# A change to a kernel

A Trainium2 kernel in raw Bass. Each change is traced through the code before it is run; then its result is given, and at the end why.

## The inputs

From the reference program:

~~~python
D_MODEL = 1024
BATCH = 1
SEQ = 256
DEPTH = 1
DEC_BATCH = 1
DEC_SEQ = 64
PAST_LEN = 512
CHUNK = 64
HEAD_DIM = 64
MIX_DIM = D_MODEL
ATT_DIM = MIX_DIM // 2
N_HEADS = ATT_DIM // HEAD_DIM
N_KV_HEADS = max(1, N_HEADS // 4)
Q_PER_KV = N_HEADS // N_KV_HEADS
KV_DIM = N_KV_HEADS * HEAD_DIM
CONV_DIM = MIX_DIM - ATT_DIM
CONV_W = 3
WINDOW = 128
WIN_CHUNKS = WINDOW // CHUNK
IN_DIM = ATT_DIM + 2 * KV_DIM + 3 * CONV_DIM
SPLITS = (ATT_DIM, ATT_DIM + KV_DIM, ATT_DIM + 2 * KV_DIM,
          ATT_DIM + 2 * KV_DIM + CONV_DIM, ATT_DIM + 2 * KV_DIM + 2 * CONV_DIM)
N_EXPERTS = 32
TOP_K = 4
D_FF = D_MODEL
SWIGLU_LIMIT = 7.0
SWIGLU_ALPHA = 1.702
ROW_BLOCK = 128
EPS = 1e-6
NEG = -1e30
kernel_name = 'hybrid_swa_sink_shortconv_moe_stream_step'
_drawn_inputs = setup_inputs
def setup_inputs(seed: int = 0) -> dict:
    key = jax.random.key(seed)
    ks = jax.random.split(key, 19)
    win_cache = min(WINDOW, PAST_LEN)
    def nrm(k, shape, scale=1.0):
        return jax.random.normal(k, shape, jnp.float32) * scale
    return {
        'x_prompt': nrm(ks[0], (BATCH, SEQ, D_MODEL)),
        'x_sample': nrm(ks[1], (DEC_BATCH, DEC_SEQ, D_MODEL)),
        'cache_k': nrm(ks[2], (DEPTH, DEC_BATCH, win_cache, N_KV_HEADS, HEAD_DIM)),
        'cache_v': nrm(ks[3], (DEPTH, DEC_BATCH, win_cache, N_KV_HEADS, HEAD_DIM)),
        'state_conv': nrm(ks[4], (DEPTH, DEC_BATCH, CONV_W - 1, CONV_DIM)),
        'norm1_g': 1.0 + nrm(ks[5], (DEPTH, D_MODEL), 0.1),
        'w_in': nrm(ks[6], (DEPTH, D_MODEL, IN_DIM), D_MODEL ** -0.5),
        'q_norm_g': 1.0 + nrm(ks[7], (DEPTH, HEAD_DIM), 0.1),
        'k_norm_g': 1.0 + nrm(ks[8], (DEPTH, HEAD_DIM), 0.1),
        'sinks': nrm(ks[9], (DEPTH, N_HEADS), 1.0),
        'conv_w': nrm(ks[10], (DEPTH, CONV_W, CONV_DIM), CONV_W ** -0.5),
        'w_out': nrm(ks[11], (DEPTH, MIX_DIM, D_MODEL), MIX_DIM ** -0.5),
        'norm2_g': 1.0 + nrm(ks[12], (DEPTH, D_MODEL), 0.1),
        'w_router': nrm(ks[13], (DEPTH, D_MODEL, N_EXPERTS), D_MODEL ** -0.5),
        'b_router': nrm(ks[14], (DEPTH, N_EXPERTS), 0.01),
        'w_gu': nrm(ks[15], (DEPTH, N_EXPERTS, D_MODEL, 2 * D_FF), D_MODEL ** -0.5),
        'b_gu': nrm(ks[16], (DEPTH, N_EXPERTS, 2 * D_FF), 0.01),
        'w_down': nrm(ks[17], (DEPTH, N_EXPERTS, D_FF, D_MODEL), D_FF ** -0.5),
        'b_down': nrm(ks[18], (DEPTH, N_EXPERTS, D_MODEL), 0.01),
    }
def setup_inputs(seed=0):
    import zlib
    import numpy as np
    out = dict(_drawn_inputs(seed))
    spreads = {}
    factors = {'q_norm_g': 2.719, 'sinks': 8.0, 'b_gu': 8.0, 'b_down': 8.0}
    for name, (base, spread) in spreads.items():
        noise = np.random.default_rng([zlib.crc32(name.encode()), seed]).standard_normal(out[name].shape)
        drawn = base * np.exp(spread * noise) if base else spread * noise
        out[name] = __import__('jax').numpy.asarray(drawn.astype(out[name].dtype))
    for name, factor in factors.items():
        out[name] = (out[name] * factor).astype(out[name].dtype)
    return out
~~~

## The kernel

This version passes the check below. Parts that the changes do not touch are left out, as marked.

~~~python
import itertools
from contextlib import ExitStack
import concourse.bass as bass
from concourse import mybir
ALU = mybir.AluOpType
ACT = mybir.ActivationFunctionType
AX = mybir.AxisListType
F32 = mybir.dt.float32
F32R = mybir.dt.float32r
I32 = mybir.dt.int32
P = 128
CHUNK = 64
HEAD_DIM = 64
TOP_K = 4
# ... lines 15 to 17 left out
CAP = 64
NO_LOGIT = 3.0e38
def hybrid_layer_kernel(nc, x_prompt, x_sample, cache_k, cache_v, state_conv, norm1_g, w_in, q_norm_g,
# ... lines 21 to 23 left out
    SEQ, D = x_prompt.shape[1:]
    DEC = x_sample.shape[1]
# ... lines 26 to 32 left out
    WIN = cache_k.shape[2]
    NE = w_router.shape[2]
    FF = w_down.shape[2]
    KT = D // P
    FT = FF // P
    CT = CONV // P
    TOK = SEQ + DEC
    NT = 3
    TT = [(0, P), (P, P), (2 * P, DEC)]
    HALF = D // 2
# ... lines 43 to 47 left out
    PAIRS = NE // 2
    ROUNDS = -(-TOK // CAP)
    FLAT = 2 * FF
    GUC, DNC = KT, FT * D // FLAT
    CH = GUC + DNC
    FPC = FLAT // D
    RING = 17
# ... lines 55 to 58 left out
    with ctx:
        def sb(name, shape, dt=F32):
            return ctx.enter_context(nc.sbuf_tensor(name, shape, dt))
# ... lines 62 to 75 left out
        def sem(name):
            return ctx.enter_context(nc.semaphore(name))
        ps = ctx.enter_context(nc.psum_tensor("ps", [P, 8, 512], F32))
# ... lines 79 to 97 left out
        xT = [work_region.put(f"xT{b}", KT, 2 * CAP) for b in range(2)]
# ... lines 99 to 128 left out
        ident = sb("ident", [P, P])
        ones = sb("ones", [P, P])
        before = sb("before", [P, P])
# ... lines 132 to 139 left out
        b_rt = sb("b_rt", [P, NE])
        g2 = sb("g2", [P, KT])
        b_guT = sb("b_guT", [P, 2 * FT, NE])
        x = sb("x", [P, NT, D])
        hn = sb("hn", [P, NT, D])
        ckT = sb("ckT", [P, P])
        qk_room = qk_sq[:, :, :].rearrange("p a t -> p (a t)")
        probs = qk_room[:, 0:4 * 256].rearrange("p (b k) -> p b k", b=4)
        cv = qk_room[:, 4 * 256:4 * 256 + UW - (CW - 1)]
        u_out = probsT[0:CW - 1, :, :]
        smx = sb("smx", [P, 8, 4])
# ... lines 151 to 157 stand in the diff
        gates = sb("gates", [P, NT, NE])
        gsum = sb("gsum", [P, NT])
        rank = sb("rank", [P, NT, NE])
        counts = sb("counts", [P, NE], I32)
        most = sb("most", [P, 1])
        most_i = sb("most_i", [P, 1], I32)
        gate_row = sb("gate_row", [P, 1])
        x_in = [sem(f"x_in{t}") for t in range(2)]
        wqkv_in, wch_in, wb_in, wo_in = sem("wqkv_in"), sem("wch_in"), sem("wb_in"), sem("wo_in")
        first_marked = sem("first_marked")
        b_down_in, sink_in, router_in = sem("b_down_in"), sem("sink_in"), sem("router_in")
        vec_in, bias_in, ck_in, cv_in = (sem(n) for n in ("vec_in", "bias_in", "ck_in", "cv_in"))
        chunk_in = [sem(f"chunk_in{q}") for q in range(RING)]
        chunk_used = sem("chunk_used")
        kv_stored = sem("kv_stored")
        y_stored = sem("y_stored")
        zeroed, consts, eps_set, heads_set = sem("zeroed"), sem("consts"), sem("eps_set"), sem("heads_set")
        router_set, conv_pad = sem("router_set"), sem("conv_pad")
        x_sumsq, x_std, x_rstd, x_scaled = (sem(n) for n in ("x_sumsq", "x_std", "x_rstd", "x_scaled"))
        vec_turned, vec_ready = sem("vec_turned"), sem("vec_ready")
        bias_turned, bias_ready = sem("bias_turned"), sem("bias_ready")
        x_turned, xnT_ready = sem("x_turned"), sem("xnT_ready")
        qk_done, qk_squared, head_ss, head_std, head_rstd, qk_ready = (sem(n) for n in (
            "qk_done", "qk_squared", "head_ss", "head_std", "head_rstd", "qk_ready"))
        v_done, v_ready = sem("v_done"), sem("v_ready")
        u_kept, conv_stored, wo_used = sem("u_kept"), sem("conv_stored"), sem("wo_used")
        bch_done, c_copied, u_ready, cv_step, conv_mixed = (sem(n) for n in (
            "bch_done", "c_copied", "u_ready", "cv_step", "conv_mixed"))
        sink_set, scores_done, smx_step, smx_neg, exp_done, probs_ready = (sem(n) for n in (
            "sink_set", "scores_done", "smx_step", "smx_neg", "exp_done", "probs_ready"))
        probs_turned, probsT_ready, att_done, att_mixed = (sem(n) for n in (
            "probs_turned", "probsT_ready", "att_done", "att_mixed"))
        k_turned, k_out_ready, u_turned, u_out_ready = (sem(n) for n in (
            "k_turned", "k_out_ready", "u_turned", "u_out_ready"))
        out_done, h_ready, h_sumsq, h_std, h_rstd, hn_ready = (sem(n) for n in (
            "out_done", "h_ready", "h_sumsq", "h_std", "h_rstd", "hn_ready"))
        h_turned, hT_ready, logits_done = sem("h_turned"), sem("hT_ready"), sem("logits_done")
        fold_set, parts_done, parts_copied = sem("fold_set"), sem("parts_done"), sem("parts_copied")
        router_scaled, counted = sem("router_scaled"), sem("counted")
        route, top_ready, gexp_done, sel_ready, ranked, rank_ready = (sem(n) for n in (
            "route", "top_ready", "gexp_done", "sel_ready", "ranked", "rank_ready"))
        counts_ready = sem("counts_ready")
        rows_moved, round_set = sem("rows_moved"), sem("round_set")
        gates_turned, gatesT_ready = sem("gates_turned"), sem("gatesT_ready")
# ... lines 202 to 207 stand in the diff
        g_copied, u_copied, gu_turned = sem("g_copied"), sem("u_copied"), sem("gu_turned")
        g_biased, g_ready, u_biased, u_clipped, sig_ready, gs_ready, he_ready = (sem(n) for n in (
            "g_biased", "g_ready", "u_biased", "u_clipped", "sig_ready", "gs_ready", "he_ready"))
        yh_ready, yl_ready = sem("yh_ready"), sem("yl_ready")
        scattered, last_but_one, added, y_ready = (sem(n) for n in ("scattered", "last_but_one", "added", "y_ready"))
# ... lines 213 to 233 left out
        def gu_banks(j):
            return ps[:, 0:4, :] if j == 0 else ps[:, 4:8, :]
        def by_feature(banks):
            return banks.rearrange("p a n -> p (a n)").rearrange("p (a f c) -> p a f c", a=2, c=2 * CAP)
        def gathered_banks(j):
            first = 4 if j < 2 else 2
            return ps[:, first:first + 2, :].rearrange("p a n -> p (a n)").rearrange("p (k c) -> p k c", c=2 * CAP)
        Y = ps[:, 2:4, :]
        OT = ps[:, 1, :]
        GT = ps[0:NE, 7, 0:NT * P]
# ... lines 244 to 250 stand in the diff
        for j in range(PAIRS + 1):
            for pair, chunks in ((j, range(GUC)), (j - 1, range(GUC, CH))):
# ... lines 253 to 272 stand in the diff
        def key_window(c):
            if c == SAMPLE:
                return 0, WIN + DEC
            first = max(0, c - WIN // CHUNK)
            return (first % 2) * CHUNK, (c + 1 - first) * CHUNK
        def features(part, f):
# ... lines 279 to 288 stand in the diff
            with eng.If(top > CAP):
                n_reg = eng.alloc_register("n_block_" + str(eng.engine).split(".")[-1])
                eng.reg_mov(n_reg, 1)
                if at_start:
                    at_start()
                with eng.Fori(1, ROUNDS) as q:
                    if each_round:
                        each_round(q)
                    with eng.Fori(0, NE) as e:
                        have = eng.value_load(counts[0:1, bass.ds(e, 1)], min_val=0, max_val=TOK)
                        with eng.If(have > q * CAP):
# ... lines 300 to 306 left out
        def _(sp):
# ... lines 308 to 311 left out
            sp.dma_start(x[:, 0:2, :], x_prompt.rearrange("b (t p) d -> p (b t) d", p=P)).then_inc(x_in[0], 16)
            sp.dma_start(x[0:DEC, 2, :], x_sample[0]).then_inc(x_in[1], 16)
            sp.dma_start(w_qkv[:, :, :], in_dram[:, :, 0:QKV]).then_inc(wqkv_in, 16)
            sp.wait_ge(bias_in, 16)
            sp.wait_ge(sink_in, 16)
            sp.dma_start(w_chc[:, :, :], in_dram[:, :, QKV + CONV:IN_DIM]).then_inc(wch_in, 16)
            sp.dma_start(w_b[:, :, :], in_dram[:, :, QKV:QKV + CONV]).then_inc(wb_in, 16)
# ... lines 319 to 324 left out
            for first, many in LOADS:
                for n in range(first, first + many):
                    if n == FREE_SLOTS:
                        sp.wait_ge(v_done, 1)
                    if n == QKV_SLOTS:
                        sp.wait_ge(bch_done, 3 * CT)
                    if BCH_SLOTS <= n < BCH_SLOTS + MIX // 2 - 1:
                        sp.wait_ge(wo_used, n - BCH_SLOTS + 1)
                    if n == BCH_SLOTS + MIX // 2 - 1:
                        sp.wait_ge(out_done, 2 * NT)
                        sp.wait_ge(u_kept, 2)
# ... lines 336 to 353 stand in the diff
                sp.dma_start(out_rows, x[:, 0:2, :]).then_inc(y_stored, 16)
                sp.dma_start(y_sample[0], x[0:DEC, 2, :]).then_inc(y_stored, 16)
                sp.wait_ge(y_stored, 16 * 6)
            def again(n, e):
                sp.wait_ge(chunk_used, n * CH + ALL - CH)
                for c in range(0, CH, 2):
                    load(e, c, 2, c)
            further_rounds(sp, again, at_end=store_again)
            sp.wait_ge(y_stored, 16 * 4)
            sp.wait_ge(kv_stored, 6 * 16)
            sp.wait_ge(conv_stored, 2 * 16)
        @block.gpsimd
        def _(pool):
            pool.memset(ident[:, :], 0.0).then_inc(zeroed, 1)
# ... lines 368 to 377 left out
            pool.memset(hn[DEC:P, NT - 1, :], 0.0).then_inc(hn_padded, 1)
            pool.memset(x[DEC:P, NT - 1, :], 0.0).then_inc(x_padded, 1)
# ... lines 380 to 382 left out
            pool.dma_start(rows_of(new_k_sample)[0:roll, :], ck_nat[DEC:WIN, :]).then_inc(kv_stored, 16)
            pool.wait_ge(cv_in, 16)
            pool.dma_start(rows_of(new_v_sample)[0:roll, :], cv_nat[DEC:WIN, :]).then_inc(kv_stored, 16)
# ... lines 386 to 389 left out
            pool.dma_start(b_rt[:, :], b_router.to_broadcast([P, NE])).then_inc(router_in, 16)
            pool.dma_start(rows_of(new_v_prompt), v_nat[:, 1, :]).then_inc(kv_stored, 16)
            pool.dma_start(rows_of(new_v_sample)[roll:WIN, :], v_nat[0:DEC, 2, :]).then_inc(kv_stored, 16)
            pool.wait_ge(k_out_ready, 2)
            pool.dma_start(rows_of(new_k_prompt), k_out[:, 0, :]).then_inc(kv_stored, 16)
            pool.dma_start(rows_of(new_k_sample)[roll:WIN, :], k_out[0:DEC, 1, :]).then_inc(kv_stored, 16)
# ... lines 396 to 401 left out
        def _(pe):
            mm = nc.tensor.matmul
# ... lines 404 to 559 left out
            def turn_h(t, out, tiles=range(KT)):
                _, n = TT[t]
# ... lines 562 to 564 left out
            def logit_parts(t):
                _, n = TT[t]
# ... lines 567 to 572 left out
            def logits(t):
                _, n = TT[t]
                pe.wait_ge(parts_copied, NTH_TILE.index(t) + 1)
                mm(LG[t][0:n, :], lg_parts[:, 0:n], fold[:, :], start=True, stop=True).then_inc(logits_done, 1)
            def ranks_first():
# ... lines 578 to 581 left out
                for t in (0, 2):
                    mm(RK_LAST[:, 0, :], ones[:, :], sel[:, t, :], start=(t == 0), stop=False, skip_group_check=True)
            def ranks_last():
                pe.wait_ge(sel_ready, NT)
                mm(RK_LAST[:, 0, :], before[:, :], sel[:, 1, :], start=False, stop=True, skip_group_check=True
                   ).then_inc(ranked, 1)
                for t in range(NT):
                    last = mm(COUNTS, ones[:, :], sel[:, t, :], start=(t == 0), stop=(t == NT - 1),
                              skip_group_check=True)
                last.then_inc(counted, 1)
            def gather(j, half, tiles=range(NT), experts=2, some=slice(None)):
# ... lines 593 to 599 stand in the diff
            pe.wait_ge(att_mixed, NCH)
            pe.wait_ge(conv_mixed, CT)
            project_out(0, 0)
            project_out(0, 1)
# ... lines 604 to 620 left out
            logits(2)
            pe.wait_ge(h_ready, 5)
            turn_h(1, TURNED_HALF[0], range(KT // 2))
            project_out(1, 1, range(MIX // 2, MIX - 1))
            ranks_first()
            project_out(1, 1, range(MIX - 1, MIX))
            pe.wait_ge(first_marked, 1)
            pe.wait_ge(hn_padded, 1)
            pe.wait_ge(hn_ready, 2)
# ... lines 630 to 645 stand in the diff
                for s in range(2):
                    for j in range(CT):
                        last = nc.tensor.transpose(ps[0:CW - 1, 6 + s, j * P:(j + 1) * P], u_last[:, s, j, :],
                                                   ident[:, :])
                last.then_inc(u_turned, 1)
            def turn_gates():
                pe.wait_ge(rank_ready, 1)
                for t in range(NT):
                    last = nc.tensor.transpose(GT[:, t * P:(t + 1) * P], gates[:, t, :], ident[:, :])
                last.then_inc(gates_turned, 1)
            def gate_up(j, k):
                first, second = NTH[(2 * j, k)], NTH[(2 * j + 1, k)]
# ... lines 658 to 665 left out
                even.then_inc(chunk_used, 1)
                odd.then_inc(chunk_used, 1)
            def down(j, m, hid=he, out=Y):
                first, second = NTH[(2 * j, GUC + m)], NTH[(2 * j + 1, GUC + m)]
# ... lines 670 to 679 left out
                even.then_inc(chunk_used, 1)
                odd.then_inc(chunk_used, 1)
            def turn_gu(told, banks):
                for part, copied in enumerate((g_copied, u_copied)):
                    pe.wait_ge(copied, told)
                    for f in range(FT):
                        last = nc.tensor.transpose(by_feature(banks)[:, part, f, :], gu_sb[:, features(part, f)],
                                                   ident[:, :])
                    last.then_inc(gu_turned, 1)
# ... lines 689 to 694 left out
            def scatter(j, u):
                t, half = u // 2, u % 2
                cols = slice(half * HALF, (half + 1) * HALF)
                for y in (y_hi, y_lo):
                    last = mm(ps[:, half, :], ohT[:, t * P:(t + 1) * P], y[:, cols],
                              start=(y is y_hi), stop=(y is y_lo and j != BIASED), skip_group_check=True)
                if j == BIASED:
                    last = mm(ps[:, half, :], gatesT[:, t * P:(t + 1) * P], b_dn[:, cols], start=False, stop=True,
                              skip_group_check=True)
                last.then_inc(scattered, 1)
            def keep_left():
                pe.wait_ge(added, 2 * NT * (PAIRS - 2))
                pe.wait_ge(u_biased, PAIRS)
                pe.wait_ge(x_padded, 1)
                for t in range(NT):
# ... lines 710 to 732 stand in the diff
                            pe.wait_ge(yl_ready, j - 1)
                            if j - 2 == BIASED:
                                pe.wait_ge(gatesT_ready, 1)
                                pe.wait_ge(b_down_in, 16)
                        else:
                            pe.wait_ge(added, 2 * NT * (j - 2) + k - 1)
                        scatter(j - 2, k - 1)
                        scatter(j - 2, k)
                    if k in (3, 5) and j + 1 < PAIRS:
# ... lines 742 to 745 left out
                        gather(j + 1, (k - 3) // 2).then_inc(gathered, 1)
# ... lines 747 to 749 left out
                if j + 1 < PAIRS:
                    pe.wait_ge(xT_front, j + 2)
                    pe.wait_ge(xT_back, j + 2)
                else:
                    pe.wait_ge(yl_ready, j - 1)
                for m in range(DNC):
# ... lines 756 to 758 left out
                    if m == 0:
                        turn_gu(j + 1, gu_banks(j))
                        if j == 1:
                            pe.wait_ge(u_biased, 1)
                        else:
                            pe.wait_ge(added, 2 * NT * (j - 1))
                        turn_oh(j)
            L = PAIRS - 1
# ... lines 767 to 778 stand in the diff
                    if a == FPC - 1:
                        pe.wait_ge(last_in, 32)
                    for half in range(2):
                        f = FT - FPC + a
                        cols = slice(a * D + half * HALF, a * D + (half + 1) * HALF)
                        even = mm(Y_LAST[0:CAP, half, :], he_last[:, f, 0:CAP], ring[:, first % RING, cols],
                                  start=False, stop=(f == FT - 1))
                        odd = mm(Y_LAST[CAP:P, half, :], he_last[:, f, CAP:P], ring[:, second % RING, cols],
                                 start=False, stop=(f == FT - 1))
                        if a == FPC - 1:
                            even.then_inc((front_down, chunk_used)[half], 1)
                            odd.then_inc((front_down, chunk_used)[half], 1)
            pe.wait_ge(he_ready, PAIRS)
            pe.wait_ge(u_biased, PAIRS)
            for m in range(DNC - 1):
                down(L, m, he_last, Y_LAST)
                if m == 0:
                    pe.wait_ge(ohT_ready, L)
                    turn_oh(PAIRS)
                else:
# ... lines 799 to 804 stand in the diff
            down_last()
            for half in range(2):
                pe.wait_ge((front_yh, yh_ready)[half], (1, PAIRS)[half])
# ... lines 808 to 814 stand in the diff
                for half in range(2):
                    gather(PAIRS, half, experts=1).then_inc(gathered, 1)
                turn_oh(n + PAIRS)
                pe.wait_ge(xT_front, n + PAIRS)
                pe.wait_ge(xT_back, n + PAIRS)
                GU = gu_banks(PAIRS)
                for k in range(GUC):
                    pe.wait_ge(chunk_in[k // 2 * 2], n * 16 + 16 * N_LANDED[k // 2 * 2])
                    for c in range(FLAT // 512):
                        last = mm(GU[0:CAP, c, :], xT[0][:, k, 0:CAP], ring[:, k, c * 512:(c + 1) * 512],
                                  start=(k == 0), stop=(k == KT - 1))
                    last.then_inc(chunk_used, 1)
                turn_gu(n + PAIRS, GU)
                pe.wait_ge(he_ready, n + PAIRS)
                for m in range(DNC):
                    pe.wait_ge(chunk_in[GUC + m // 2 * 2], n * 16 + 16 * N_LANDED[GUC + m // 2 * 2])
# ... lines 831 to 836 left out
                    last.then_inc(chunk_used, 1)
                pe.wait_ge(ohT_ready, n + PAIRS)
                pe.wait_ge(yl_ready, n + PAIRS)
                for u in range(2 * NT):
                    t, half = u // 2, u % 2
                    if u >= 2:
                        pe.wait_ge(added, n * 2 * NT + ADDED_LATE + u - 1)
# ... lines 844 to 846 left out
                    last.then_inc(scattered, 1)
            further_rounds(pe, again)
        @block.scalar
        def _(act):
            A = nc.scalar.activation
            rows = vec_rows
            act.dma_start(rows[V_G1:V_G1 + KT, :], norm1_g.rearrange("l (k p) -> (l k) p", p=P)).then_inc(vec_in, 16)
            act.dma_start(rows[V_CONV:V_CONV + CW * CT, :],
                           conv_w.rearrange("l w (c p) -> (l w c) p", p=P)).then_inc(vec_in, 16)
            for g in range(2):
                half = slice(g * HEAD_DIM, (g + 1) * HEAD_DIM)
                act.dma_start(rows[V_QG:V_QG + 1, half], q_norm_g).then_inc(vec_in, 16)
                act.dma_start(rows[V_KG:V_KG + 1, half], k_norm_g).then_inc(vec_in, 16)
            act.dma_start(rows[V_STATE:V_G2, :],
                           state_conv.rearrange("l b r (c p) -> (l b r c) p", p=P)).then_inc(vec_in, 16)
            act.dma_start(rows[V_G2:NV, :], norm2_g.rearrange("l (k p) -> (l k) p", p=P)).then_inc(vec_in, 16)
            act.dma_start(ck_nat[:, :], cache_k[0, 0].rearrange("t h d -> t (h d)")).then_inc(ck_in, 16)
            act.dma_start(cv_nat[:, :], cache_v[0, 0].rearrange("t h d -> t (h d)")).then_inc(cv_in, 16)
            act.dma_start(sink_row[:, :], sinks.to_broadcast([P, NH])).then_inc(sink_in, 16)
# ... lines 866 to 889 left out
            nc.scalar.copy(v_nat[:, 0:2, :].rearrange("p t n -> p (t n)"), ps[:, V_BANK, 0:2 * P]).then_inc(v_ready, 1)
            nc.scalar.copy(v_nat[0:DEC, 2, :], ps[0:DEC, V_BANK, 2 * P:3 * P]).then_inc(v_ready, 1)
            root_head(QT)
            def exps(c):
                off, n = key_window(c)
                act.wait_ge(smx_neg, 2 * (c + 1))
                for b in range(4):
                    A(probs[:, b, off:off + n], SC[:, b, off:off + n], ACT.Exp, bias=smx[:, 2, b:b + 1],
                      scale=HEAD_DIM ** -0.5, accum_out=smx[:, 4, b:b + 1]).then_inc(exp_done, 1)
                A(smx[:, 5, :], smx[:, 3, :], ACT.Exp).then_inc(exp_done, 1)
# ... lines 900 to 909 left out
            for n in range(3 * CT):
                if n % 3 == 0:
# ... lines 912 to 914 left out
                    nc.scalar.copy(c_sb[:, :], ps[:, BCH_BANK[0], 0:TOK]).then_inc(c_copied, 1)
# ... lines 916 to 920 left out
                elif n == 1:
                    act.wait_ge(k_turned, 1)
                    nc.scalar.copy(k_out[:, 0, :], KO[:, 0, :]).then_inc(k_out_ready, 1)
                    nc.scalar.copy(k_out[0:DEC, 1, :], KO[0:DEC, 1, :]).then_inc(k_out_ready, 1)
            act.wait_ge(u_ready, CT)
            for s, at in enumerate((SEQ, UW - (CW - 1))):
                nc.scalar.copy(u_last[:, s, :, :], uT[:, :, at:at + CW - 1]).then_inc(u_kept, 1)
            def square_h(t):
                _, n = TT[t]
# ... lines 930 to 933 left out
                A(junk_h[0:n, :], x[0:n, t, :], ACT.Square, accum_out=st[0:n, 0, t:t + 1]).then_inc(h_sumsq, 1)
            def root_h(t):
                _, n = TT[t]
                act.wait_ge(h_sumsq, NTH_TILE.index(t) + 1)
                A(st[0:n, 1, t:t + 1], st[0:n, 0, t:t + 1], ACT.Sqrt, bias=eps[0:n, :], scale=1.0 / D
                  ).then_inc(h_std, 1)
# ... lines 940 to 946 stand in the diff
                act.wait_ge(parts_done, 4 * (nth + 1))
                if nth:
                    act.wait_ge(logits_done, nth)
                nc.scalar.copy(lg_parts[:, 0:n], LG_PARTS[t][:, 0:n]).then_inc(parts_copied, 1)
            square_h(0)
            act.wait_ge(h_turned, 1)
            nc.scalar.copy(hT[:, :, :], TURNED).then_inc(hT_ready, 1)
# ... lines 954 to 959 left out
            nc.scalar.copy(hT_short[:, :, :], TURNED_SHORT).then_inc(hT_ready, 1)
# ... lines 961 to 963 left out
            nc.scalar.copy(hT[:, 0:KT // 2, :], TURNED_HALF[0]).then_inc(hT_ready, 1)
# ... lines 965 to 968 left out
            def exp_gates():
                act.wait_ge(top_ready, NT)
                for t, (_, n) in enumerate(TT):
                    A(gates[0:n, t, :], lg[0:n, t, :], ACT.Exp, bias=neg_top[0:n, t:t + 1]).then_inc(gexp_done, 1)
            def copy_g(banks):
                nc.scalar.copy(gu_sb[:, 0:FF], banks[:, 0:2, :].rearrange("p a n -> p (a n)")).then_inc(g_copied, 1)
            def sigmoid(told, j):
                act.wait_ge(g_ready, told)
                A(xT[j % 2][:, :, :], ge[:, :, :], ACT.Sigmoid, scale=ALPHA).then_inc(sig_ready, 1)
# ... lines 978 to 982 left out
            for j in range(PAIRS):
                if j == 0:
                    act.wait_ge(gates_turned, 1)
                    nc.scalar.copy(gatesT[:, :], GT).then_inc(gatesT_ready, 1)
                    act.wait_ge(u_turned, 1)
                    for s in range(2):
                        nc.scalar.copy(u_out[:, s, :], ps[0:CW - 1, 6 + s, :]).then_inc(u_out_ready, 1)
                if j >= 1:
                    sigmoid(j, j - 1)
                if j >= 2:
                    act.wait_ge(chunk_used, used_up_to(2 * j - 3, CH - 1))
                    act.wait_ge(scattered, 2 * NT * (j - 2))
                    scale_y(j - 1, Y)
                act.wait_ge(chunk_used, used_up_to(2 * j + 1, GUC - 1))
# ... lines 997 to 1000 left out
            act.wait_ge(chunk_used, used_up_to(NE - 3, CH - 1))
            act.wait_ge(scattered, 2 * NT * (PAIRS - 2))
# ... lines 1003 to 1006 left out
            A(y_hi[:, 0:HALF], Y_LAST[:, 0, :], ACT.Copy, scale=gate_row[:, 0:1]).then_inc(front_yh, 1)
            act.wait_ge(chunk_used, ALL)
            A(y_hi[:, HALF:D], Y_LAST[:, 1, :], ACT.Copy, scale=gate_row[:, 0:1]).then_inc(yh_ready, 1)
            for t, (_, n) in enumerate(TT):
                act.wait_ge(scattered, 2 * NT * (PAIRS - 2) + t + 1)
                nc.scalar.copy(x[0:n, t, 0:HALF], ps[0:n, LAST_BANK[2 * t], :]).then_inc(front_added, 1)
# ... lines 1013 to 1020 stand in the diff
                copy_g(gu_banks(PAIRS))
                sigmoid(n + PAIRS, PAIRS)
                act.wait_ge(chunk_used, n * CH + ALL)
# ... lines 1024 to 1026 left out
        def _(dve):
# ... lines 1028 to 1032 left out
            for g in range(2):
                half = slice(g * HEAD_DIM, (g + 1) * HEAD_DIM)
                V.memset(head_ones[half, half], 1.0).then_inc(heads_set, 1)
            for q in range(P // NE):
                part = slice(q * NE, (q + 1) * NE)
# ... lines 1038 to 1044 stand in the diff
                V.reciprocal(st[0:n, 2, t:t + 1], st[0:n, 1, t:t + 1]).then_inc(x_rstd, 1)
                dve.wait_ge(x_rstd, t + 1)
                V.tensor_scalar(hn[0:n, t, :], x[0:n, t, :], st[0:n, 2, t:t + 1], None, ALU.mult
                                ).then_inc(x_scaled, 1)
# ... lines 1049 to 1052 left out
            for t, (t0, n) in enumerate(TT):
# ... lines 1054 to 1062 left out
            for i in range(1 + QT):
# ... lines 1064 to 1066 left out
                if i == 0:
                    V.scalar_tensor_tensor(out=kT[:, :], in0=ps[:, QK_BANK[i], 0:TOK], scalar=vec[:, V_KG:V_KG + 1],
                                           in1=qk_sq[:, i, :], op0=ALU.mult, op1=ALU.mult).then_inc(qk_ready, 1)
# ... lines 1070 to 1084 left out
            def softmax(c):
# ... lines 1086 to 1092 left out
                V.scalar_tensor_tensor(out=smx[:, 1, :], in0=smx[:, 0, :], scalar=HEAD_DIM ** -0.5, in1=sink[:, :],
                                       op0=ALU.mult, op1=ALU.max).then_inc(smx_step, 1)
                dve.wait_ge(smx_step, S + 2)
                V.tensor_scalar(smx[:, 2, :], smx[:, 1, :], -1.0, None, ALU.mult).then_inc(smx_neg, 1)
# ... lines 1097 to 1104 left out
            def convolve(j):
# ... lines 1106 to 1120 left out
                V.tensor_scalar(cv[:, :], uT[:, j, 0:W], tap(0), None, ALU.mult).then_inc(cv_step, 1)
                dve.wait_ge(cv_step, 3 * j + 2)
                V.scalar_tensor_tensor(out=cv[:, :], in0=uT[:, j, 1:1 + W], scalar=tap(1), in1=cv[:, :],
                                       op0=ALU.mult, op1=ALU.add).then_inc(cv_step, 1)
                dve.wait_ge(cv_step, 3 * j + 3)
                V.scalar_tensor_tensor(out=cv[:, :], in0=uT[:, j, 2:2 + W], scalar=tap(2), in1=cv[:, :],
                                       op0=ALU.mult, op1=ALU.add).then_inc(rows_moved, 1)
# ... lines 1128 to 1146 left out
            def add_h(t, half):
                _, n = TT[t]
# ... lines 1149 to 1152 left out
            def invert_h(t):
                _, n = TT[t]
                dve.wait_ge(h_std, NTH_TILE.index(t) + 1)
                V.reciprocal(st[0:n, 2, t:t + 1], st[0:n, 1, t:t + 1]).then_inc(h_rstd, 1)
            n_route = [0]
            def then(ins):
                n_route[0] += 1
                ins.then_inc(route, 1)
                dve.wait_ge(route, n_route[0])
            def choose(t):
                _, n = TT[t]
                nth = NTH_TILE.index(t)
                dve.wait_ge(logits_done, nth + 1)
                dve.wait_ge(h_rstd, nth + 1)
# ... lines 1167 to 1174 stand in the diff
            def rank_tiles(tiles, src, told):
                dve.wait_ge(ranked, told)
                then(V.scalar_tensor_tensor(out=rank[:, tiles, :], in0=src, scalar=1.0, in1=sel[:, tiles, :],
                                            op0=ALU.add, op1=ALU.mult))
                n = len(range(NT)[tiles])
# ... lines 1180 to 1186 stand in the diff
            add_h(0, 0)
            add_h(0, 1)
            add_h(2, 0)
            add_h(2, 1)
# ... lines 1191 to 1195 left out
            rank_tiles(slice(0, NT, 2), RK[:, :, :], 1).then_inc(first_marked, 1)
            add_h(1, 1)
            dve.wait_ge(h_turned, 4)
            V.tensor_copy(hT[:, KT // 2:KT, :], TURNED_HALF[1]).then_inc(hT_ready, 1)
            invert_h(1)
            choose(1)
            rank_tiles(slice(1, 2), RK_LAST[:, :, :], 2).then_inc(oh_ready, 1)
# ... lines 1203 to 1221 left out
            def mark_gates(told, e, experts=2):
                V.tensor_tensor(
                    ohg[:, :, 0:experts, :],
                    row_ids[:, :].unsqueeze(1).unsqueeze(1).to_broadcast([P, NT, experts, CAP]),
                    rank[:, :, bass.ds(e, experts)].unsqueeze(3).to_broadcast([P, NT, experts, CAP]), ALU.is_equal
                    ).then_inc(ohg_step, 1)
                dve.wait_ge(ohg_step, told)
                V.tensor_tensor(ohg[:, :, 0:experts, :], ohg[:, :, 0:experts, :],
                                gates[:, :, bass.ds(e, experts)].unsqueeze(3).to_broadcast([P, NT, experts, CAP]),
                                ALU.mult).then_inc(ohg_ready, 1)
            def split_ohT(told, to):
# ... lines 1233 to 1245 stand in the diff
                each = 2 * CAP // experts
                def biased(part, to):
                    to_e = to[:, :, :].rearrange("p f (s c) -> p f s c", c=each)
                    bias = b_guT[:, part * FT:(part + 1) * FT, bass.ds(e, experts)].unsqueeze(3)
                    return V.tensor_tensor(to_e,
                                           by_feature(banks)[:, part, :, :].rearrange("p f (s c) -> p f s c", c=each),
                                           bias.to_broadcast([P, FT, experts, each]), ALU.add)
# ... lines 1253 to 1260 left out
            def hidden(told, j, to=he):
                sg = xT[j % 2]
                dve.wait_ge(sig_ready, told)
                V.tensor_tensor(sg[:, :, :], ge[:, :, :], sg[:, :, :], ALU.mult).then_inc(gs_ready, 1)
                dve.wait_ge(u_clipped, told)
                dve.wait_ge(gs_ready, told)
                V.scalar_tensor_tensor(out=to[:, :, :], in0=ue[:, :, :], scalar=1.0, in1=sg[:, :, :],
                                       op0=ALU.add, op1=ALU.mult).then_inc(he_ready, 1)
            def split_yl(told, rows):
                dve.wait_ge(yh_ready, told)
                V.scalar_tensor_tensor(out=y_lo[:, :], in0=rows.rearrange("p a n -> p (a n)"),
                                       scalar=gate_row[:, 0:1], in1=y_hi[:, :],
                                       op0=ALU.mult, op1=ALU.subtract).then_inc(yl_ready, 1)
            def add_rows(base, u, bank):
                t, half = u // 2, u % 2
                _, m = TT[t]
                cols = slice(half * HALF, (half + 1) * HALF)
# ... lines 1278 to 1284 stand in the diff
                    dve.wait_ge(gathered, 2 * (j + 1))
                    mark(2 * j + 2).then_inc(oh_ready, 1)
                if j == 0:
# ... lines 1288 to 1290 left out
                if j == 1:
                    gate_and_up(1, gu_banks(0), 0)
                if j >= 1:
                    if j >= 2:
                        dve.wait_ge(chunk_used, used_up_to(2 * j - 3, CH - 1))
                    hidden(j, j - 1)
                if j >= 2:
                    dve.wait_ge(gate_ready, j - 1)
                    dve.wait_ge(scattered, 2 * NT * (j - 2))
# ... lines 1300 to 1311 left out
                dve.wait_ge(chunk_used, used_up_to(2 * j + 1, GUC - 1))
# ... lines 1313 to 1315 left out
                if j >= 1:
                    gate_and_up(j + 1, gu_banks(j), 2 * j)
                    dve.wait_ge(scattered, 2 * NT * (j - 1))
# ... lines 1319 to 1326 left out
            dve.wait_ge(scattered, 2 * NT * (PAIRS - 2))
# ... lines 1328 to 1332 left out
            for half in range(2):
                dve.wait_ge((front_yh, yh_ready)[half], (1, PAIRS)[half])
                cols = slice(half * HALF, (half + 1) * HALF)
# ... lines 1336 to 1342 stand in the diff
            def next_round(q):
                V.tensor_scalar(row_ids[:, :], row_ids[:, :], float(CAP), None, ALU.add).then_inc(round_set, 1)
                dve.wait_ge(round_set, q)
                V.memset(smx[:, 0, 2:3], 0.0)
            def again(n, e):
                dve.wait_ge(added, n * 2 * NT + ADDED_LATE)
# ... lines 1349 to 1354 left out
                dve.wait_ge(chunk_used, n * CH + ALL - DNC)
# ... lines 1356 to 1362 left out
            further_rounds(dve, again, next_round, at_start=lambda: dve.wait_ge(y_stored, 16 * 4),
# ... lines 1364 to 1385 left out
~~~

## The check

Each version is built for the chip and then run in the instruction-level simulator with its race detector on. The run must end, and the outputs must be finite and agree with the reference within bounds. A version can fail by a data race, a semaphore race, a deadlock, NaN or inf, wrong values, a read of memory that it has not written, or a refusal by the build. The simulator fills memory that was never written with NaN and refuses most reads of bytes that still belong to an earlier tile.

## Change 1, to the kernel above

~~~diff
--- before.py
+++ after.py
@@ -151,7 +151,6 @@
         st = sb("st", [P, 4, NT])
         lg = sb("lg", [P, NT, NE])
         top8 = sb("top8", [P, NT, 8])
-        top4 = sb("top4", [P, NT, 8])
         left = sb("left", [P, NT, NE])
         sel = sb("sel", [P, NT, NE])
         neg_top = sb("neg_top", [P, NT])
@@ -202,6 +201,7 @@
         oh_ready, ohg_step, ohg_ready, oh_turned, gate_ready, ohT_ready = (sem(n) for n in (
             "oh_ready", "ohg_step", "ohg_ready", "oh_turned", "gate_ready", "ohT_ready"))
         gathered, xT_front, xT_back = sem("gathered"), sem("xT_front"), sem("xT_back")
+        first_gathered, xT_first = sem("first_gathered"), sem("xT_first")
         hn_padded, x_padded = sem("hn_padded"), sem("x_padded")
         last_in, front_down, front_yh, front_yl, front_added = (sem(n) for n in (
             "last_in", "front_down", "front_yh", "front_yl", "front_added"))
@@ -244,7 +244,7 @@
         Y_LAST = ps[:, 4:6, :]
         LAST_BANK = [0, 2, 6, 3, 7, 1]
         BIASED = 6
-        ADDED_LATE = 2 * NT * (PAIRS - 2) - NT
+        ADDED_LATE = 2 * NT * (PAIRS - 2) - 4
         gu_dram = w_gu.rearrange("l e (m p a) f -> (l e) m p (a f)", a=2, p=P)
         dn_dram = w_down.rearrange("l e (m p a) n -> (l e) m p (a n)", a=2 * FPC, p=P)
         IN_USE, ORDER = [], []
@@ -253,20 +253,21 @@
                 if 0 <= pair < PAIRS:
                     IN_USE += [(2 * pair + s, c) for c in chunks for s in range(2)]
                     ORDER += [(2 * pair + s, c + a) for c in chunks[::2] for s in range(2) for a in range(2)]
+        ALL, FINE = len(ORDER), 2 * GUC + 4
+        ORDER[ALL - FINE:] = IN_USE[ALL - FINE:]
         NTH = {ec: n for n, ec in enumerate(ORDER)}
-        ALL = len(ORDER)
         def used_up_to(e, c):
             return IN_USE.index((e, c)) + 1
         LOADS = []
-        for n in range(0, ALL - 4, 2):
+        for n in range(0, ALL - FINE, 2):
             LOADS += [(n, 2)] if n % RING < RING - 1 else [(n, 1), (n + 1, 1)]
-        LOADS += [(ALL - 4, 1), (ALL - 2, 1)]
+        LOADS += [(n, 1) for n in range(ALL - FINE, ALL - 2)]
         LANDED, N_LANDED = {}, [0] * RING
         for n, many in LOADS:
             N_LANDED[n % RING] += 1
             for a in range(many):
                 LANDED[n + a] = (chunk_in[n % RING], 16 * N_LANDED[n % RING])
-        for n in (ALL - 3, ALL - 1):
+        for n in (ALL - 2, ALL - 1):
             N_LANDED[n % RING] += 1
             LANDED[n] = (chunk_in[n % RING], 16 * N_LANDED[n % RING])
         in_dram = w_in.rearrange("l (k p) n -> p (l k) n", p=P)
@@ -279,10 +280,9 @@
             m, a = f // (2 * FPC), f % (2 * FPC)
             first = part * FF + m * 2 * FPC * P + a
             return slice(first, first + 2 * FPC * (P - 1) + 1, 2 * FPC)
-        def as_tiles(rows):
-            return rows.rearrange("r (m a p) -> r m p a", a=2, p=P)
-        def as_features(rows):
-            return rows.rearrange("r (m p a) -> r m p a", a=2, p=P)
+        def tile_features(k):
+            first = k // 2 * 2 * P + k % 2
+            return slice(first, first + 2 * P - 1, 2)
         def further_rounds(eng, step, each_round=None, at_start=None, at_end=None):
             eng.wait_ge(counts_ready, 2)
             top = eng.value_load(most_i[0:1, 0:1], min_val=0, max_val=TOK)
@@ -336,18 +336,17 @@
                 if first + many > RING:
                     sp.wait_ge(chunk_used, max(used_up_to(*ORDER[n - RING]) for n in range(max(RING, first), first + many)))
                 load(*ORDER[first], many, first % RING)
-            sp.wait_ge(chunk_used, max(used_up_to(*ORDER[n - RING]) for n in (ALL - 3, ALL - 1)))
+            sp.wait_ge(chunk_used, max(used_up_to(*ORDER[n - RING]) for n in (ALL - 2, ALL - 1)))
             for a in range(FPC):
-                for n in (ALL - 3, ALL - 1):
+                for n in (ALL - 2, ALL - 1):
                     e, c = ORDER[n]
                     first = (c - GUC) % 2 * FLAT + a * D
                     sp.dma_start(ring[:, n % RING, a * D:(a + 1) * D], dn_dram[e, (c - GUC) // 2][:, first:first + D]
                                  ).then_inc((chunk_in[n % RING], last_in)[a], 16)
             out_rows = y_prompt[0].rearrange("(t p) d -> p t d", p=P)
-            sp.wait_ge(added, ADDED_LATE + NT + 2)
-            sp.dma_start(out_rows[:, :, HALF:D], x[:, 0:2, HALF:D]).then_inc(y_stored, 16)
-            sp.wait_ge(added, ADDED_LATE + NT + 3)
-            sp.dma_start(y_sample[0][:, HALF:D], x[0:DEC, 2, HALF:D]).then_inc(y_stored, 16)
+            for t in range(2):
+                sp.wait_ge(added, 2 * NT * (PAIRS - 2) + t + 1)
+                sp.dma_start(out_rows[:, t, HALF:D], x[:, t, HALF:D]).then_inc(y_stored, 16)
             def store_again():
                 sp.wait_ge(y_ready, 1)
                 sp.wait_ge(y_stored, 16 * 4)
@@ -593,7 +592,7 @@
                 out = gathered_banks(j)
                 for k in range(half * KT // 2, (half + 1) * KT // 2)[some]:
                     for t in tiles:
-                        last = mm(out[:, k, 0:experts * CAP], hn[:, t, k * P:(k + 1) * P],
+                        last = mm(out[:, k, 0:experts * CAP], hn[:, t, tile_features(k)],
                                   oh[:, t, 0:experts, :].rearrange("p s c -> p (s c)"),
                                   start=(t == 0 and k % (KT // 2) == 0), stop=(t == tiles[-1]), skip_group_check=True)
                 return last
@@ -630,16 +629,16 @@
             gather(0, 0, (0, 2), some=slice(0, 2))
             pe.wait_ge(h_ready, 6)
             turn_h(1, TURNED_HALF[1], range(KT // 2, KT))
-            gather(0, 0, (0, 2), some=slice(2, 4))
+            gather(0, 0, (0, 2), some=slice(2, 3))
             pe.wait_ge(hT_ready, 4)
             logit_parts(1)
+            gather(0, 0, (0, 2), some=slice(3, 4))
+            logits(1)
             gather(0, 1, (0, 2), some=slice(0, 2))
-            logits(1)
-            gather(0, 1, (0, 2), some=slice(2, 4))
             ranks_last()
             pe.wait_ge(oh_ready, 1)
             pe.wait_ge(hn_ready, NT)
-            gather(0, 0, (1,)).then_inc(gathered, 1)
+            gather(0, 0, (1,), some=slice(0, 2)).then_inc(first_gathered, 1)
             def turn_u():
                 pe.wait_ge(u_kept, 2)
                 pe.wait_ge(gatesT_ready, 1)
@@ -710,23 +709,29 @@
                     mm(ps[:, LAST_BANK[2 * t], :], ident[:, :], x[:, t, 0:HALF], start=True, stop=False,
                        skip_group_check=True)
             for j in range(PAIRS):
-                pe.wait_ge(xT_front, j + 1)
+                pe.wait_ge(*((xT_front, j + 1) if j else (xT_first, 1)))
                 if j == 1:
                     pe.wait_ge(u_out_ready, 2)
                 if j >= 2:
                     pe.wait_ge(u_biased, j)
                 for k in range(GUC):
+                    if j == 0 and k == 2:
+                        pe.wait_ge(xT_front, 1)
                     if k == (KT // 2 if j == 0 else 0):
                         pe.wait_ge(xT_back, j + 1)
                     gate_up(j, k)
-                    if k == 3 and j == 0:
-                        turn_u()
-                    if k == 1:
-                        if j == 0:
+                    if j == 0:
+                        if k == 0:
+                            gather(0, 0, (1,), some=slice(2, 4)).then_inc(gathered, 1)
+                        if k == 1:
+                            gather(0, 1, (0, 2), some=slice(2, 4))
                             gather(0, 1, (1,)).then_inc(gathered, 1)
+                        if k == 4:
                             turn_gates()
-                        if j == 1:
-                            turn_gu(1, gu_banks(0))
+                        if k == 6:
+                            turn_u()
+                    if j == 1 and k == 1:
+                        turn_gu(1, gu_banks(0))
                     if k in (1, 3, 5) and j >= 2:
                         if k == 1:
                             pe.wait_ge(ohT_ready, j - 1)
@@ -767,12 +772,13 @@
             def scatter_last(y, to, half, start, stop):
                 for t in range(NT):
                     last = mm(ps[:, LAST_BANK[2 * t + half], :], to[:, t * P:(t + 1) * P],
-                              y[:, half * HALF:(half + 1) * HALF], start=start, stop=stop, skip_group_check=True)
+                              y[:, half * HALF:(half + 1) * HALF], start=start and t < 2, stop=stop,
+                              skip_group_check=True)
                     if stop:
                         last.then_inc(scattered, 1)
                 return last
             def down_last():
-                first, second = ALL - 3, ALL - 1
+                first, second = ALL - 2, ALL - 1
                 for n in (first, second):
                     pe.wait_ge(*LANDED[n])
                 for a in range(FPC):
@@ -799,6 +805,9 @@
                     if m == 1:
                         pe.wait_ge(yl_ready, L)
                         pe.wait_ge(ohT_ready, PAIRS)
+                    if m == 2:
+                        mm(ps[:, LAST_BANK[5], :], ident[:, :], x[:, 2, HALF:D], start=True, stop=False,
+                           skip_group_check=True)
                     scatter_last(y_hi, ohT, m - 1, m == 2, False)
                     last = scatter_last(y_lo, ohT, m - 1, False, False)
             last.then_inc(last_but_one, 1)
@@ -808,7 +817,7 @@
                 scatter_last(y_hi, ohT_last, half, False, False)
                 pe.wait_ge((front_yl, yl_ready)[half], (1, PAIRS)[half])
                 scatter_last(y_lo, ohT_last, half, False, True)
-            pe.wait_ge(front_added, NT)
+            pe.wait_ge(front_added, NT + 1)
             def again(n, e):
                 pe.wait_ge(added, n * 2 * NT + ADDED_LATE)
                 pe.wait_ge(oh_ready, n + PAIRS)
@@ -940,7 +949,7 @@
             def scale_h(t):
                 _, n = TT[t]
                 act.wait_ge(h_rstd, NTH_TILE.index(t) + 1)
-                A(as_tiles(hn[0:n, t, :]), as_features(x[0:n, t, :]), ACT.Copy, scale=st[0:n, 2, t:t + 1]).then_inc(hn_ready, 1)
+                A(hn[0:n, t, :], x[0:n, t, :], ACT.Copy, scale=st[0:n, 2, t:t + 1]).then_inc(hn_ready, 1)
             def copy_parts(t):
                 _, n = TT[t]
                 nth = NTH_TILE.index(t)
@@ -1013,8 +1022,10 @@
             act.wait_ge(front_added, 2)
             act.dma_start(y_prompt[0].rearrange("(t p) d -> p t d", p=P)[:, :, 0:HALF], x[:, 0:2, 0:HALF]
                           ).then_inc(y_stored, 16)
-            act.wait_ge(front_added, 3)
-            act.dma_start(y_sample[0][:, 0:HALF], x[0:DEC, 2, 0:HALF]).then_inc(y_stored, 16)
+            act.wait_ge(scattered, 2 * NT * (PAIRS - 1))
+            nc.scalar.copy(x[0:DEC, 2, HALF:D], ps[0:DEC, LAST_BANK[5], :]).then_inc(front_added, 1)
+            act.wait_ge(front_added, 4)
+            act.dma_start(y_sample[0], x[0:DEC, 2, :]).then_inc(y_stored, 16)
             def again(n, e):
                 act.wait_ge(scattered, n * 2 * NT + 2 * NT * (PAIRS - 2))
                 act.wait_ge(chunk_used, n * CH + ALL - DNC)
@@ -1038,7 +1049,6 @@
                 V.tensor_copy(fold[part, :], ident[part, part]).then_inc(fold_set, 1)
             V.memset(gates[DEC:P, NT - 1, :], 0.0).then_inc(router_set, 1)
             V.memset(sel[DEC:P, NT - 1, :], 0.0).then_inc(router_set, 1)
-            V.memset(top4[:, :, :], NO_LOGIT).then_inc(router_set, 1)
             V.memset(uT[:, :, 0:CW - 1], 0.0).then_inc(conv_pad, 1)
             for t, (_, n) in enumerate(TT):
                 dve.wait_ge(x_std, t + 1)
@@ -1167,8 +1177,8 @@
                 then(V.scalar_tensor_tensor(out=lg[0:n, t, :], in0=LG[t][0:n, :], scalar=st[0:n, 2, t:t + 1],
                                             in1=b_rt[0:n, :], op0=ALU.mult, op1=ALU.add))
                 then(V.max(top8[0:n, t, :], lg[0:n, t, :]))
-                then(V.tensor_copy(top4[0:n, t, 0:TOP_K], top8[0:n, t, 0:TOP_K]))
-                then(V.match_replace(left[0:n, t, :], top4[0:n, t, :], lg[0:n, t, :], -NO_LOGIT))
+                then(V.memset(top8[0:n, t, TOP_K:], NO_LOGIT))
+                then(V.match_replace(left[0:n, t, :], top8[0:n, t, :], lg[0:n, t, :], -NO_LOGIT))
                 V.tensor_tensor(sel[0:n, t, :], left[0:n, t, :], lg[0:n, t, :], ALU.not_equal).then_inc(sel_ready, 1)
                 V.tensor_scalar(neg_top[0:n, t:t + 1], top8[0:n, t, 0:1], -1.0, None, ALU.mult).then_inc(top_ready, 1)
                 dve.wait_ge(sel_ready, nth + 1)
@@ -1180,7 +1190,7 @@
                 return V.tensor_tensor(oh[:, tiles, :, :],
                                        row_ids[:, :].unsqueeze(1).unsqueeze(1).to_broadcast([P, n, 2, CAP]),
                                        rank[:, tiles, 0:2].unsqueeze(3).to_broadcast([P, n, 2, CAP]), ALU.is_equal)
-            dve.wait_ge(router_set, 3)
+            dve.wait_ge(router_set, 2)
             dve.wait_ge(router_in, 48)
             V.tensor_tensor(w_rt[:, :, :], w_rt[:, :, :],
                             vec[:, V_G2:NV].unsqueeze(2).to_broadcast([P, KT, NE]), ALU.mult).then_inc(router_scaled, 1)
@@ -1233,13 +1243,13 @@
                 dve.wait_ge(oh_turned, told)
                 V.tensor_reduce(gate_row[:, :], OT[:, 0:NT * P], AX.X, ALU.add).then_inc(gate_ready, 1)
                 V.tensor_scalar(to[:, :], OT[:, 0:NT * P], 0.0, None, ALU.is_gt).then_inc(ohT_ready, 1)
+            def move_xT(j, tiles):
+                n = len(range(KT)[tiles])
+                return V.tensor_tensor(xT[j % 2][:, tiles, :], gathered_banks(j)[:, tiles, :],
+                                       g2[:, tiles].unsqueeze(2).to_broadcast([P, n, 2 * CAP]), ALU.mult)
             def copy_xT(told, j, half):
-                tiles = slice(half * KT // 2, (half + 1) * KT // 2)
-                gain = g2[:, tiles].unsqueeze(2)
                 dve.wait_ge(gathered, 2 * told - 1 + half)
-                V.tensor_tensor(xT[j % 2][:, tiles, :], gathered_banks(j)[:, tiles, :],
-                                gain.to_broadcast([P, KT // 2, 2 * CAP]), ALU.mult
-                                ).then_inc((xT_front, xT_back)[half], 1)
+                move_xT(j, slice(half * KT // 2, (half + 1) * KT // 2)).then_inc((xT_front, xT_back)[half], 1)
             def copy_u(banks):
                 V.tensor_copy(gu_sb[:, FF:FLAT], banks[:, 2:4, :].rearrange("p a n -> p (a n)")).then_inc(u_copied, 1)
             def gate_and_up(told, banks, e, experts=2):
@@ -1278,7 +1288,10 @@
                 dve.wait_ge(scattered, base + u + 1)
                 V.tensor_tensor(x[0:m, t, cols], ps[0:m, bank, :], x[0:m, t, cols], ALU.add).then_inc(added, 1)
             dve.wait_ge(kv_stored, 6 * 16)
-            copy_xT(1, 0, 0)
+            dve.wait_ge(first_gathered, 1)
+            move_xT(0, slice(0, 2)).then_inc(xT_first, 1)
+            dve.wait_ge(gathered, 1)
+            move_xT(0, slice(2, 4)).then_inc(xT_front, 1)
             copy_xT(1, 0, 1)
             for j in range(PAIRS):
                 if j + 1 < PAIRS:
@@ -1336,7 +1349,7 @@
                 V.scalar_tensor_tensor(out=y_lo[:, cols], in0=Y_LAST[:, half, :], scalar=gate_row[:, 0:1],
                                        in1=y_hi[:, cols], op0=ALU.mult, op1=ALU.subtract
                                        ).then_inc((front_yl, yl_ready)[half], 1)
-            for t, (_, n) in enumerate(TT):
+            for t, (_, n) in enumerate(TT[:2]):
                 dve.wait_ge(scattered, 2 * NT * (PAIRS - 2) + NT + t + 1)
                 V.tensor_tensor(x[0:n, t, HALF:D], ps[0:n, LAST_BANK[2 * t + 1], :], x[0:n, t, HALF:D], ALU.add
                                 ).then_inc(added, 1)
~~~

### Trace

**Step 1, hunks in order.**
- `top4` buffer removed.
- Semaphores `first_gathered` and `xT_first` added.
- `ADDED_LATE` changes from 84-3=81 to 84-4=80.
- `ORDER` tail of FINE=20 follows `IN_USE`, single loads fill the tail, and the split chunks become 382 and 383.
- `as_tiles`/`as_features` give way to `tile_features`.
- SP stores the right half of tiles 0 and 1 separately.
- `gather` reads strided `hn`; PE gathers (banks 4, 5), `turn_gates` and `turn_u` move.
- `scatter_last` starts only t<2; an identity matmul seeds bank 1 from x tile 2.
- PE waits `front_added` 4.
- `scale_h` writes `hn` plainly.
- ACT copies bank 1 to x and stores y_sample whole.
- `top8` is padded by a memset; `router_set` 3 becomes 2.
- `move_xT` splits the first copy; the last DVE add loop is `TT[:2]`.

**Step 2, constants.** KT=8, GUC=8, DNC=4, CH=12, PAIRS=16, ALL=384, RING=17. `IN_USE` ends with pair 15 gate/up at 352..367, pair 14 down at 368..375 and pair 15 down at 376..383. The cut is at 364. Old `ORDER` 364..367 is (30,6),(30,7),(31,6),(31,7). The new one is (30,6),(31,6),(30,7),(31,7). Groups of four align with the cut, so nothing is lost or repeated. Chunks 382, 383 are (30,11),(31,11), the same pair that 381, 383 named before. `down_last` uses 382, 383 too.

**Step 3, ring reuse.** Slots of 382, 383 are 8, 9; the previous tenants are 365=(31,6) and 366=(30,7). SP waits for the larger `used_up_to` of both. Load 364 waits for 347, load 381 for 364. Loads run ahead of use by up to about 17, so no cycle appears. The halves increment `chunk_in` of slot 8/9 once each and `last_in` twice, meeting `last_in` 32. `N_LANDED` is counted by the same lists, so the later-round waits stay consistent. `load` itself is left out, but calls with many=1 existed already, odd chunks included.

**Step 4, can a shared semaphore be ambiguous?** Load 365 increments `chunk_in[8]` after only ORDER[348] is used, while PE may still have to wait for 349 on that semaphore. Chunk 348's own wait needed the same value, so the pair has landed before load 365 is issued; the `>=` cannot be met early. Load 17 against chunk 1 on slot 0 is the same relation (load 17 waits `chunk_used` 1). The later increment cannot satisfy anything prematurely.

**Step 5, feature layout.** Old `hn` at m*256+a*128+p held x at m*256+2p+a. `tile_features(k)` gives first=(k//2)*256+k%2 and 128 elements of step 2. For k=0 that is 0,2..254; for k=7 it is 769..1023, in range. The same values reach each xT tile, so `g2` and the weights still match. The `hn` rows 64..127 of tile 2 are zeroed by Pool, with `hn_padded` waited. Uses of the removed helpers in omitted lines cannot be seen.

**Step 6, first gather, accumulation bits.** Half 0 is bank 4, half 1 is bank 5. Starts come only at t==0 with k=0 and k=4. k=2 and k=3 are written later with clear bits: t=0 overwrites, t=2 adds, t=1 adds. k=6,7 now run after `gate_up(0,1)`; that writes banks 0..3, so bank 5's bits survive. `ranks_last` starts a COUNTS group in between, but the old order already had live partial sums in banks 4 and 5 across it. The same holds for `logit_parts(1)` against bank 4. The Trainium skill's PSUM page says `first_mm` clears the whole bank for the quadrants written; no new start falls into either bank.

**Step 7, bank 4 between PE and DVE.** PE gathers t=1 for k=0,1, incrementing `first_gathered`. DVE then moves tiles 0:2 and increments `xT_first`. PE waits `xT_first` 1 before `gate_up(0,0)`, hence before it writes k=2,3 to bank 4. DVE moves 2:4 after `gathered` 1, while PE fills bank 5. PE waits `xT_front` 1 at k==2, before `gather(1,0)` at k=3 rewrites bank 4. Bank 5 is read after `gathered` 2; `xT_back` is waited at k==4, before `gather(1,1)` at k=5. No collision and no cycle. `oh` is remarked only after `gathered` 2, which follows the late k=6,7 gathers.

**Step 8, turns moved.** `turn_gates` at k=4 writes bank 7, ACT copies it, and `turn_u` at k=6 waits `gatesT_ready` before writing banks 6, 7. ACT's order (`gates_turned`, `u_turned`, then `chunk_used` 16) agrees. PE waits `u_out_ready` 2 before j=1 writes banks 4..7. One question remains: `turn_u` once preceded `gather(1,0)` and now follows it, so DVE may write `xT[1]` before `u_last` is read. Whether `u_last` shares those bytes is in the omitted allocations; it stays unproven.

**Step 9, router.** `V.max` fills `top8`, and `then` waits on it. The memset covers columns 4..7 of the n rows, and `then` waits again. `match_replace` sees four true values and four 3e38 values, as with `top4`. `neg_top` reads column 0, untouched. `then` is called as often as before. `router_set` now has gates and sel increments: 2, matching the wait.

**Step 10, bank 1 seed.** At final m==2 PE writes `LAST_BANK[5]`=1. OT is in bank 1; `ohT_ready` PAIRS, waited at m==1, follows DVE's reduction and comparison of OT. x tile 2 right half needs all 14 pairs added: PE waited `added` 2*3*14=84 at j=15, m==0. Rows 64..127 are Pool zeros, ordered by `x_padded` in `keep_left`, which the unstarted half 0 scatters depend on; its call is in omitted lines. The matmul has 512 fp32 columns, one bank. Then t=0 and t=1 start banks 2 and 3, and t=2 adds onto the seed in bank 1. Banks 2 and 3 held Y, released by `yl_ready` L.

**Step 11, does ACT's copy double-count or race?** `scattered` ends at 84+3+3=90, and ACT waits 90 before reading bank 1. That follows PE's read of x, so the overwrite of x is ordered. The value is x plus pairs 14 and 15, and DVE no longer adds that tile. DVE reads banks 2 and 3 at 88 and 89; bank 1 is separate. `front_added` goes 3 to 4 and ACT waits 4 before the whole-row DMA.

**Step 12, totals.** `added` ends at 86; ADDED_LATE+6=86 for n=1. SP waits 85 and 86. `y_stored` gets two from SP and two from ACT: 64, as waited. DVE's later rounds wait `y_stored` 64, covering ACT's store and write. PE waits `front_added` 4 before reusing bank 1.

**Step 13, weighing.** No printed line yields a fault. The riskiest new access is the seed of bank 1, closed by `ohT_ready` PAIRS and `added` 84, and its reader by `scattered` 90. Residual doubt is the placement of `u_last` and hidden uses of removed names. The forecast is that the version passes.

Verdict before the run: it passes the check (chance of passing: 84 in 100).

### Result

The version passed the check. It also gave the right result on a Trainium2 chip.

## Why change 1 passed

A near version failed with a data race:

~~~text
PsumBankConflict: PSUM bank conflict (core 0): DVE READ(ps) and the earlier PE WRITE(ps) both use PSUM bank 4, partitions 0-31, and nothing orders them: the earlier instruction is PE instruction #420 and engine DVE is only synchronized with PE instructions through #418.
Prior Instruction I-1167 :  PE Matmult out=[dt.float32@ps_set+2432:[[4096, 128], [1, 128]]] in=[dt.float32@oh_64_set+128:[[384, 128], [1, 128]], dt.float32@hn_set+1281:[[3072, 128], [2, 128]]] start_tensor_calc=False stop_tensor_calc=True tile_size=(128, 128) tile_position=(0, 0)  update:S[gathered]++1
[cut]
~~~

From that version to this one:

~~~diff
--- before.py
+++ after.py
@@ -640,5 +640,4 @@
             pe.wait_ge(hn_ready, NT)
             gather(0, 0, (1,), some=slice(0, 2)).then_inc(first_gathered, 1)
-            gather(0, 0, (1,), some=slice(2, 4)).then_inc(gathered, 1)
             def turn_u():
                 pe.wait_ge(u_kept, 2)
@@ -723,4 +722,6 @@
                     gate_up(j, k)
                     if j == 0:
+                        if k == 0:
+                            gather(0, 0, (1,), some=slice(2, 4)).then_inc(gathered, 1)
                         if k == 1:
                             gather(0, 1, (0, 2), some=slice(2, 4))
~~~

The tight spot is PSUM bank 4 in the first gather. `gather(0, 0, (1,), some=slice(0, 2)).then_inc(first_gathered, 1)` finishes k=0 and 1, and DVE then reads them with `move_xT(0, slice(0, 2))`. Columns k=2 and 3 lie in that same bank and still need their t=1 matmuls.

The near version issued those matmuls right after the first pair. DVE's wait on `first_gathered` covers nothing after it. The message names PE #420, which updates `gathered`. Its output offset 2432 is 2048+384, so k=3 in bank 4. Its `hn` offset 1281 is 1024+257, so t=1, k=3. DVE was synchronized only through #418, likely the k=1 matmul that raises `first_gathered`. The reader is likely `move_xT(0, slice(0, 2))`.

Here the second gather follows `gate_up(0, 0)`, so it sits behind PE's `pe.wait_ge(*((xT_front, j + 1) if j else (xT_first, 1)))`, which at j=0 waits for `xT_first` 1. DVE raises `xT_first` only when its read is done. DVE reads the bank again only after `gathered` 1, and PE rewrites it only after `xT_front` 1.

The rule is that two engines may not touch one bank and quadrant unordered, even at different columns. The message reports it, and the Trainium skill's PSUM page describes it as a hardware error.

The trace in hindsight. The forecast was right. Step 7 decided it: it puts `xT_first` 1 ahead of the k=2 and 3 writes to bank 4, exactly the order the near version lacked.

Recounted and holding: the cut at 364, slots 8 and 9, `added` 84 then 86, `scattered` 88, 89 and 90, and `y_stored` 64.

Steps 3, 5, 6, 8 and 10 touch left-out lines: the body of `load`, other users of the removed helpers, the banks of COUNTS and the logits, the bytes of `u_last`, and the call of `keep_left`. The simulator pass shows the build finds no missing name and the detector no race over `u_last`. The right result on the chip is a separate observation.

To carry over. When a PSUM hand-over is split so that a reader starts on part of a bank, check that the producer's remaining writes to that same bank wait for the reader's completion, since disjoint columns do not separate two engines.
